# A change to a kernel

A Trainium2 kernel in raw Bass. Each change is traced through the code before it is run; then its result is given, and at the end why.

## The inputs

From the reference program:

~~~python
D_MODEL = 2048
BATCH = 1
SEQ = 1024
DEPTH = 1
DEC_BATCH = 8
DEC_SEQ = 16
PAST_LEN = 1024
CHUNK = 64
WINDOW = 128
WIN_CHUNKS = WINDOW // CHUNK
ATT_WIDTH = D_MODEL // 2
GLA_WIDTH = D_MODEL - ATT_WIDTH
HEAD_DIM = 64
N_HEADS = ATT_WIDTH // HEAD_DIM
N_KV = 4
GQA_REP = N_HEADS // N_KV
N_GLA = 4
GLA_DV = GLA_WIDTH // N_GLA
GLA_DK = GLA_DV // 2
GLA_KW = N_GLA * GLA_DK
GATE_RANK = 16
GATE_TAU = 16.0
EPS = 1e-6
ATT_SCALE = HEAD_DIM ** -0.5
ATT_CACHE = min(WINDOW, PAST_LEN)
IN_SIZES = (ATT_WIDTH, N_KV * HEAD_DIM, N_KV * HEAD_DIM, ATT_WIDTH,
            GLA_KW, GLA_KW, GLA_WIDTH, GLA_WIDTH, GATE_RANK)
IN_TOTAL = sum(IN_SIZES)
SPLITS = tuple(int(s) for s in np.cumsum(IN_SIZES)[:-1])
kernel_name = "hymba_swa_sink_gla_streaming_step"
_drawn_inputs = setup_inputs
def setup_inputs(seed: int = 0) -> dict:
    key = jax.random.key(seed)
    ks = jax.random.split(key, 16)
    f32 = jnp.float32
    nrm = jax.random.normal
    return {
        "x_prompt": nrm(ks[0], (BATCH, SEQ, D_MODEL), f32),
        "x_sample": nrm(ks[1], (DEC_BATCH, DEC_SEQ, D_MODEL), f32),
        "cache_k": nrm(ks[2], (DEPTH, DEC_BATCH, ATT_CACHE, N_KV, HEAD_DIM), f32),
        "cache_v": nrm(ks[3], (DEPTH, DEC_BATCH, ATT_CACHE, N_KV, HEAD_DIM), f32),
        "state_gla": nrm(ks[4], (DEPTH, DEC_BATCH, N_GLA, GLA_DK, GLA_DV), f32) * 0.5,
        "norm_g": 1.0 + 0.02 * nrm(ks[5], (DEPTH, D_MODEL), f32),
        "w_in": nrm(ks[6], (DEPTH, D_MODEL, IN_TOTAL), f32) * D_MODEL ** -0.5,
        "w_gate_up": nrm(ks[7], (DEPTH, GATE_RANK, GLA_KW), f32) * GATE_RANK ** -0.5,
        "b_gate": 0.1 * nrm(ks[8], (DEPTH, GLA_KW), f32),
        "q_norm_g": 1.0 + 0.02 * nrm(ks[9], (DEPTH, HEAD_DIM), f32),
        "k_norm_g": 1.0 + 0.02 * nrm(ks[10], (DEPTH, HEAD_DIM), f32),
        "sinks": 0.5 * nrm(ks[11], (DEPTH, N_HEADS), f32),
        "gla_norm_g": 1.0 + 0.02 * nrm(ks[12], (DEPTH, GLA_DV), f32),
        "w_out": nrm(ks[13], (DEPTH, ATT_WIDTH + GLA_WIDTH, D_MODEL), f32) * (ATT_WIDTH + GLA_WIDTH) ** -0.5,
    }
def setup_inputs(seed=0):
    import zlib
    import numpy as np
    out = dict(_drawn_inputs(seed))
    spreads = {}
    factors = {'q_norm_g': 64.0, 'sinks': 64.0, 'gla_norm_g': 23.926}
    for name, (base, spread) in spreads.items():
        noise = np.random.default_rng([zlib.crc32(name.encode()), seed]).standard_normal(out[name].shape)
        drawn = base * np.exp(spread * noise) if base else spread * noise
        out[name] = __import__('jax').numpy.asarray(drawn.astype(out[name].dtype))
    for name, factor in factors.items():
        out[name] = (out[name] * factor).astype(out[name].dtype)
    return out
~~~

## The kernel

This version passes the check below. Parts that the changes do not touch are left out, as marked.

~~~python
from contextlib import ExitStack
import concourse.bass as bass
from concourse import mybir
P = 128
D_MODEL = 2048
SEQ = 1024
DEC_BATCH = 8
DEC_SEQ = 16
CACHE = 128
HEAD_DIM = 64
N_HEADS = 16
N_KV = 4
GQA = N_HEADS // N_KV
N_GLA = 4
# ... lines 15 to 17 left out
TAU = 16.0
# ... lines 19 to 22 left out
NTP = SEQ // P
# ... lines 24 to 42 left out
LEVELS = (64, 32, 16, 8, 4, 2, 1)
DEC_LEVELS = (8, 4, 2, 1)
# ... lines 45 to 54 left out
M_DIAG = len(LEVELS) * 256
M_SCAN = M_DIAG + 4 * P
M_SCAN_DEC = M_SCAN + 4 * P
M_ALL = M_SCAN_DEC + 4 * P
MASKED = -1.0e30
def project(nc, sem, dram):
    (x_p, x_s, cache_k, cache_v, state, norm_g, w_in, w_up, b_gate, qg, kg, sinks, gla_g, consts, tables,
     win_kp, win_vp, gla_p, win_ks, win_vs, gla_s, h_t, o_t, w_out, y_p, y_s) = dram
    with ExitStack() as ctx:
# ... lines 64 to 71 left out
        work = sb("work", [P, 9216])
        sq_parts = sb("sq_parts", [P, 2 * TN + P], F32R)
        consts_sb = sb("consts_sb", [P, C_MASK0])
        tables_sb = sb("tables_sb", [P, M_ALL], U8)
        w_up_sb = sb("w_up_sb", [LRR + 1, N_GLA * DK])
# ... lines 77 to 97 left out
        banks = [ctx.enter_context(nc.psum_tensor(f"p1_{i}", [P, 512], F32)) for i in range(8)]
# ... lines 99 to 101 left out
        ub = banks[3:8]
# ... lines 103 to 169 left out
        sb_pt = sem("sb_pt")
        sb_s = sem("sb_s")
        sb_w = sem("sb_w")
        sb_xc = sem("sb_xc")
        sb_xt = sem("sb_xt")
        sd_ds = sem("sd_ds")
        sd_gp = sem("sd_gp")
        sd_in = [sem(f"sd_in{i}") for i in range(2)]
        sd_k = sem("sd_k")
        sd_out = [sem(f"sd_out{i}") for i in range(2)]
        sd_q = sem("sd_q")
        sd_up = sem("sd_up")
        sl_a = sem("sl_a")
        sl_b = sem("sl_b")
# ... lines 184 to 190 stand in the diff
        sl_gt = sem("sl_gt")
        sl_ini = sem("sl_ini")
        sl_k = sem("sl_k")
        sl_kt = sem("sl_kt")
        sl_ktok = sem("sl_ktok")
        sl_la = sem("sl_la")
        sl_log = sem("sl_log")
        sl_lr = sem("sl_lr")
        sl_o = sem("sl_o")
        sl_og = sem("sl_og")
        sl_on = sem("sl_on")
        sl_p = sem("sl_p")
        sl_q = sem("sl_q")
        sl_rs = sem("sl_rs")
# ... lines 205 to 210 left out
        sl_vtr = sem("sl_vtr")
        sl_zz = sem("sl_zz")
# ... lines 213 to 247 left out
        def w_raw(j, k, n):
            buf = first_raw if type(j) is int and j == 0 else raw
# ... lines 250 to 253 left out
        def _(sp):
# ... lines 255 to 265 left out
            for half in range(2):
                rows = slice(half * HEAD_DIM, half * HEAD_DIM + HEAD_DIM)
# ... lines 268 to 277 left out
            for half in range(2):
                for gp in range(2):
                    for r in range(GQA):
                        rows = slice(half * HEAD_DIM + r * DEC_SEQ, half * HEAD_DIM + r * DEC_SEQ + DEC_SEQ)
# ... lines 282 to 284 left out
            def load_w(j, col, n):
                for q in range(4):
                    if type(j) is int and j == 1:
# ... lines 288 to 291 left out
            def out_loads():
# ... lines 293 to 304 left out
                def load_pieces(first, last):
                    for p, (q, n, i) in list(enumerate(pieces()))[first:last]:
# ... lines 307 to 316 left out
                for half in range(2):
                    sp.wait_ge(sd_out[half], 16 * N_GLA)
# ... lines 319 to 332 left out
                for g in range(NGRP):
                    for k in range(4 if g == 0 else 0, KT):
# ... lines 335 to 341 left out
                        if piece_after(g, k) is not None:
# ... lines 343 to 347 left out
            def store_item(j, row, n_rows, gates=None):
                for n in range(NG):
# ... lines 350 to 352 left out
                    if gates is None:
# ... lines 354 to 419 left out
        bank_s, bank_t, bank_o = ub[0:2], ub[2:4], ub[4]
        def attend_pe(pe, t, later=0):
            def values():
                pe.wait_ge(sa_v, 16 * t + 16)
                for kt in range(2):
                    for c in range(2):
                        mm = pe.transpose(bank_t[0][:, kt * 256 + c * P:kt * 256 + c * P + P],
                                          a_v[:, c, kt * P:kt * P + P], ident)
                mm.then_inc(sa_vtr, 1)
            def scores(g):
# ... lines 430 to 432 left out
                for half in range(2):
                    rows = slice(half * HEAD_DIM, half * HEAD_DIM + HEAD_DIM)
# ... lines 435 to 438 left out
            def turn(g):
# ... lines 440 to 446 left out
            def outputs(pair):
                pe.wait_ge(sa_pt, 8 * t + (4 * pair + 5))
                pe.wait_ge(sa_out, 2 * t + (pair + 1))
                for kt in range(2):
                    for half in range(2):
                        g = 2 * pair + half
# ... lines 453 to 456 left out
            def at(*stages):
                return lambda: [f(*a) for f, *a in stages]
            stages = {1: at((values,), (scores, 0)), 7: at((scores, 1)), 15: at((turn, 0)), 17: at((scores, 2)),
                      19: at((turn, 1)), 24: at((outputs, 0)), 26: at((scores, 3)), 28: at((turn, 2)),
                      41: at((turn, 3)), 46: at((outputs, 1))}
            return {step + later * (46 - step) // 45: stage for step, stage in stages.items()}
        class attend_act:
            def __init__(self, act):
                self.act = act
            def load(self, t):
                act = self.act
                if type(t) is int and t == 1:
# ... lines 469 to 487 left out
            def exps(self, t, g):
# ... lines 489 to 491 left out
                act.activation(a_es[i], a_sk[i], ACT.Exp).then_inc(sa_e, 1)
                for r in range(GQA):
                    act.activation(a_p[i][:, r, :], a_p[i][:, r, :], ACT.Exp, bias=a_neg[i][:, r:r + 1],
                                   accum_out=a_sum[i][:, r:r + 1]).then_inc(sa_e, 1)
            def copy_probs(self, t, g):
                act = self.act
                if not (type(t) is int and 2 * t + g // 2 == 0):
                    act.wait_ge(sa_o, 2 * t + g // 2)
                for kt in range(2):
                    act.wait_ge(sa_t, 8 * t + (2 * g + kt + 1))
                    act.activation(a_pt[g % 2][:, kt, :], bank_t[kt][:, :], ACT.Copy).then_inc(sa_pt, 1)
            def copy_out(self, t, pair):
                act = self.act
                act.wait_ge(sa_o, 2 * t + (pair + 1))
                act.wait_ge(sa_st, 64 * t + 32 * pair + 16)
                act.activation(a_o, bank_o[:, :], ACT.Copy).then_inc(sa_out, 1)
                act.wait_ge(sa_out, 2 * t + (pair + 2))
                for half in range(2):
                    row = (2 * pair + half) * 256
# ... lines 511 to 513 left out
            def tile(self, t):
                def part_0():
                    self.act.wait_ge(sa_vtr, t + 1)
                    self.act.activation(a_vtok, bank_t[0][:, :].rearrange("p (k n) -> p k n", k=2), ACT.Copy)\
# ... lines 518 to 522 left out
                def part_1():
# ... lines 524 to 527 left out
                    if not (type(t) is int and t == NTP - 1):
# ... lines 529 to 533 left out
        class attend_dve:
# ... lines 535 to 540 left out
            def shift(self, t, g):
# ... lines 542 to 544 left out
                if not (type(t) is int and 4 * t + g < 2):
                    dve.wait_ge(sa_t, 8 * t + (2 * g - 2))
                for r in (0, 2, 1, 3):
                    h = GQA * g + r
                    if r < 2:
                        dve.wait_ge(sa_s, 8 * t + (2 * g + r + 1))
                        dve.nop(nofuse=True)
                    dve.tensor_tensor_reduce(
                        out=a_p[i][:, r, :], in0=bank_s[r % 2][:, (r // 2) * 256:(r // 2) * 256 + 256],
                        in1=a_mask[:, 0, :], scale=1.0, scalar=sink_row[:, h:h + 1], op0=ALU.add, op1=ALU.max,
                        accum_out=a_mx[i][:, r:r + 1]).then_inc(sa_max, 1)
                dve.wait_ge(sa_max, 16 * t + (4 * g + 5))
                dve.tensor_scalar(a_neg[i], a_mx[i], -1.0, None, ALU.mult).then_inc(sa_dv, 1)
                dve.wait_ge(sa_dv, 4 * t + (g + 1))
                dve.tensor_tensor(a_sk[i], sink_row[:, GQA * g:GQA * g + GQA], a_neg[i], ALU.add).then_inc(sa_neg, 1)
            def divide(self, t, g):
# ... lines 561 to 567 left out
                for r in range(GQA):
                    dve.tensor_scalar(a_p[i][:, r, :], a_p[i][:, r, :], a_den[i][:, r:r + 1], None, ALU.mult)\
# ... lines 570 to 581 left out
                    self.dve.tensor_copy(a_mask[:, 0, :], a_mask[:, 1, :]).then_inc(sa_mk, 1)
                    self.divide(t, 3)
                return part_0, part_1, part_2
        def four(x):
            return x.rearrange("p (h n) -> p h n", h=N_GLA)
        l_q, l_k = work[:, 0:512], work[:, 512:1024]
        l_v = work[:, 1024:2048]
        l_vtok = work[:, 2048:3072]
        l_b = work[:, 3072:3584]
        l_e = [work[:, 3584:4096], work[:, 4096:4608]]
        l_z = [work[:, 4608:5120], work[:, 5120:5632]]
        l_att = work[:, 5632:6144]
        l_qe = work[:, 6144:6656]
        l_ktok = work[:, 6656:7168]
# ... lines 596 to 606 stand in the diff
                pe.wait_ge(sl_lr, 16 * t + 16)
                pe.wait_ge(sl_up, 4 * t + 1)
                for h in range(N_GLA):
                    mm = pe.matmul(ub[0][:, h * P:h * P + P], w_up_sb[:, h * P:h * P + P], lr[:, :],
                                   start=True, stop=True)
                mm.then_inc(sl_log, 1)
            def values():
                pe.wait_ge(sl_v, 16 * t + 16)
                pe.wait_ge(sl_on, 4 * t + 1)
                for c in range(8):
# ... lines 617 to 636 stand in the diff
                if i == 1:
# ... lines 638 to 643 stand in the diff
                                   start=True, stop=True)
                mm.then_inc(sl_p, 1)
            def outputs():
                pe.wait_ge(sl_cp, len(LEVELS) * t + len(levels))
                pe.wait_ge(sl_dcp, t + 1)
                pe.wait_ge(sl_vtok, 2 * t + 2)
                for h in range(N_GLA):
                    hs = slice(h * P, h * P + P)
                    out = ub[1 + h // 2][:, (h % 2) * DV:(h % 2) * DV + DV]
                    pe.matmul(out, l_att[:, hs], l_vtok[:, h * DV:h * DV + DV], start=True, stop=False)
                    mm = pe.matmul(out, l_qe[:, hs], l_s[:, h * DV:h * DV + DV], start=False, stop=True)
                    if h % 2:
                        mm.then_inc(sl_o, 1)
                pe.wait_ge(sl_ktok, t + 1)
                for h in range(N_GLA):
                    hs = slice(h * P, h * P + P)
                    mm = pe.matmul(ub[4 * (h // 2)][:, (h % 2) * DV:(h % 2) * DV + DV], l_ktok[:, hs],
                                   l_vtok[:, h * DV:h * DV + DV], start=True, stop=True)
                    if h % 2:
                        mm.then_inc(sl_ds, 1)
            def turn(decoded=False):
                if not decoded:
                    pe.wait_ge(sl_up, 4 * t + 5)
                for c in range(8):
                    if c % 2 == 0:
                        pe.wait_ge(sl_on, 4 * t + (c // 2 + 2))
# ... lines 670 to 679 stand in the diff
                stages[step] = lambda i=i: level(i)
            return stages
        class linear_act:
            def __init__(self, act):
                self.act = act
            def load_lr(self, t):
                self.act.dma_start(lr[0:LRR, :], h_t[LR0:LR0 + LRR, ds(t * P + PAD, P)]).then_inc(sl_lr, 16)
            def load(self, t):
                act = self.act
                cols = ds(t * P + PAD, P)
                act.dma_start(four(l_q), h_t[GQ0:GK0, cols].rearrange("(c p) n -> p c n", p=P)).then_inc(sl_q, 16)
                act.dma_start(four(l_k), h_t[GK0:GV0, cols].rearrange("(c p) n -> p c n", p=P)).then_inc(sl_k, 16)
            def load_v(self, t):
                act = self.act
                if type(t) is int and t == 0:
# ... lines 695 to 697 left out
                act.dma_start(l_v.rearrange("p (c n) -> p c n", c=8),
# ... lines 699 to 707 left out
                act.sem_inc(sl_og, 1)
            def exp(self, t, i, out, in_, scale):
                self.act.activation(out, in_, ACT.Exp, scale=scale / TAU).then_inc(sl_ex, 1)
            def gates(self, t):
                act = self.act
                act.preload_act_table_set("natural_log_exp_and_others")
                act.wait_ge(sl_log, t + 1)
                act.activation(l_e[0], ub[0][:, :], ACT.Abs).then_inc(sl_a, 1)
                act.wait_ge(sl_a, 3 * t + 1)
                act.activation(l_e[0], l_e[0], ACT.Exp, scale=-1.0).then_inc(sl_a, 1)
                act.wait_ge(sl_a, 3 * t + 2)
                act.activation(l_e[0], l_e[0], ACT.Ln, bias=1.0).then_inc(sl_a, 1)
            def values(self, t):
                act = self.act
# ... lines 722 to 727 stand in the diff
                self.exp(t, 0, l_e[0], l_b, 1.0)
                n = DEC_SEQ if dec else P
                act.activation(l_eb[:, 0:4 * P // n], l_b.rearrange("p (m n) -> p m n", n=n)[:, :, n - 1],
                               ACT.Exp, scale=1.0 / TAU).then_inc(sl_eb, 1)
                act.wait_ge(sl_d, (NZ - 1) * t + 1)
                self.exp(t, 1, l_e[1], l_e[1], -1.0)
            def keys(self, t):
                self.act.wait_ge(sl_kt, t + 1)
                self.act.activation(l_ktok, ub[3][:, :], ACT.Copy).then_inc(sl_ktok, 1)
# ... lines 737 to 743 stand in the diff
                for h in range(N_GLA):
                    act.wait_ge(sl_o, 2 * t + (h // 2 + 1))
                    act.activation(l_o[:, h * DV:h * DV + DV], ub[1 + h // 2][:, (h % 2) * DV:(h % 2) * DV + DV],
                                   ACT.Square, accum_out=l_ss[:, h:h + 1]).then_inc(sl_sq, 1)
            def leave(self, t):
                act = self.act
                act.wait_ge(sl_st, 16 * t + 16)
                og = l_og.rearrange("p (h e n) -> p h e n", e=2, n=P)
                for i in range(2):
                    act.wait_ge(sl_gt, 2 * t + (i + 1))
                    bank = ub[3 + i][:, :].rearrange("p (h e n) -> p h e n", e=2, n=P)
                    for e in range(2):
                        act.activation(og[:, 2 * i:2 * i + 2, e, :], bank[:, :, e, :], ACT.Copy,
                                       scale=gn_col[:, e:e + 1]).then_inc(sl_og, 1)
                act.wait_ge(sl_og, 4 * t + 5)
                act.dma_start(o_t[D_MODEL // 2:D_MODEL, ds(t * P, P)].rearrange("(c p) n -> p c n", p=P),
                              l_og.rearrange("p (c n) -> p c n", c=8)).then_inc(sl_st, 16)
            def tile(self, t):
                def part_0():
                    self.gates(t)
                    self.load_lr(t + 1)
                    if not (type(t) is int and t == 0):
                        self.leave(t - 1)
                    self.load_v(t)
                    self.decays(t)
                    self.level(t, 0, LEVELS[0])
                    self.keys(t)
                    for i in range(1, 4):
                        self.level(t, i, LEVELS[i])
                def part_1():
                    self.values(t)
                    for i in range(4, 7):
                        self.level(t, i, LEVELS[i])
                def part_2():
                    self.act.wait_ge(sl_zz, NZ * t + NZ)
                    self.load(t + 1)
                    self.squares(t)
                return part_0, part_1, part_2
        class linear_dve:
            def __init__(self, dve):
                self.dve = dve
            def first(self):
                dve = self.dve
                dve.wait_ge(sb_w, 16 * 5)
                dve.memset(l_s, 0.0).then_inc(sl_ini, 1)
                dve.memset(l_att, 0.0).then_inc(sl_ini, 1)
                dve.memset(lr[:, :], 1.0).then_inc(sl_ini, 1)
# ... lines 791 to 801 stand in the diff
                dve.scalar_tensor_tensor(out=l_e[1], in0=ub[0][:, :], scalar=0.0, in1=l_e[0], op0=ALU.min,
                                         op1=ALU.subtract).then_inc(sl_la, 1)
                dve.wait_ge(sl_la, t + 1)
# ... lines 805 to 811 stand in the diff
                dve.wait_ge(sl_ex, NZ * t + 2)
                dve.wait_ge(sl_k, 16 * t + 16)
                dve.tensor_tensor(l_z[0], l_k, l_e[1], ALU.mult).then_inc(sl_zz, 1)
            def level(self, t, i, s):
                dve = self.dve
                dve.wait_ge(sl_ex, NZ * t + (i + 3))
                if i == 1:
# ... lines 819 to 836 stand in the diff
            def variance(self, t):
                dve = self.dve
                dve.wait_ge(sl_sq, 4 * t + 4)
                dve.tensor_scalar(l_var, l_ss, 1.0 / DV, EPS, ALU.mult, ALU.add).then_inc(sl_var, 1)
            def scale_out(self, t):
                dve = self.dve
                dve.wait_ge(sl_rs, t + 1)
                for h in range(N_GLA):
                    dve.tensor_scalar(l_o[:, h * DV:h * DV + DV],
                                      ub[1 + h // 2][:, (h % 2) * DV:(h % 2) * DV + DV],
                                      l_rstd[:, h:h + 1], None, ALU.mult).then_inc(sl_on, 1)
            def state(self, t):
                dve = self.dve
                dve.wait_ge(sl_eb, t + 1)
                for h in range(N_GLA):
                    dve.wait_ge(sl_ds, 2 * t + (h // 2 + 1))
                    sh = l_s[:, h * DV:h * DV + DV]
                    dve.scalar_tensor_tensor(out=sh, in0=sh, scalar=l_eb[:, h:h + 1],
                                             in1=ub[4 * (h // 2)][:, (h % 2) * DV:(h % 2) * DV + DV],
                                             op0=ALU.mult, op1=ALU.add).then_inc(sl_up, 1)
            def tile(self, t):
                def part_0():
                    self.gates(t)
                    self.level(t, 0, LEVELS[0])
                    for i in range(1, 4):
                        self.level(t, i, LEVELS[i])
                        self.take(t, i - 1, LEVELS[i - 1])
                def part_1():
                    for i in range(4, 7):
                        self.level(t, i, LEVELS[i])
                        self.take(t, i - 1, LEVELS[i - 1])
                def part_2():
                    self.take(t, 6, LEVELS[6])
# ... lines 870 to 873 left out
        def linear_pool(pool, t, levels, n):
            pool.wait_ge(sl_b, t + 1)
            for i, (n, at) in enumerate([(n, n - 1)] + [(2 * s, s - 1) for s in levels]):
                if i:
                    pool.wait_ge(sl_zz, NZ * t + i)
                b = l_b.rearrange("p (m n) -> p m n", n=n)
                pool.tensor_tensor(l_e[(i + 1) % 2].rearrange("p (m n) -> p m n", n=n), b,
                                   b[:, :, at:at + 1].to_broadcast([P, 4 * P // n, n]), ALU.subtract)\
                    .then_inc(sl_d, 1)
        def linear_rstd(pool, t):
            pool.wait_ge(sl_var, t + 1)
            pool.tensor_tensor(l_rstd, l_var, mhalf[:, 0:1].to_broadcast([P, N_GLA]), ALU.pow).then_inc(sl_rs, 1)
        T = NTP
        HALF = DEC_BATCH // 2
        d_s = [work[:, 0:1024], work[:, 4608:5632]]
        d_q = work[:, 3584:4608]
        d_q_own = work[:, 3584:4736].rearrange("p (s m) -> p s m", m=P + DEC_SEQ)[:, :, 0:DEC_SEQ]
        d_k = l_v
        d_bank = ub[3:5]
        class decode_pe:
# ... lines 894 to 901 stand in the diff
            def half(self, h, half):
                pe = self.pe
                out = ub[1 + h // 2][:, (h % 2) * DV:(h % 2) * DV + DV]
                vh = l_vtok[:, h * DV:h * DV + DV]
                if half == 0:
                    pe.wait_ge(sl_cp, len(LEVELS) * T + len(DEC_LEVELS))
                    pe.wait_ge(sl_dcp, T + 1)
                    pe.wait_ge(sl_vtok, 2 * T + 2)
                    pe.wait_ge(sd_q, h + 2)
                    pe.matmul(out, l_att[:, h * P:h * P + P], vh, start=True, stop=False)
                pe.wait_ge(sd_in[half], 16 * (h + 1))
                for i in range(HALF):
                    s = half * HALF + i
                    mm = pe.matmul(out, d_q[:, s * P:s * P + P], d_s[half][:, i * DV:i * DV + DV],
# ... lines 916 to 927 left out
            def out(self):
                def turn():
                    self.pe.wait_ge(sd_up, DEC_BATCH * N_GLA)
                    linear_stages(self.pe, T)[-1](decoded=True)
                return {24: turn}
        class decode_act:
            def __init__(self, act, lin):
                self.act, self.lin = act, lin
# ... lines 936 to 938 left out
                    .then_inc(sd_in[half], 16)
            def store(self, h, half):
                self.act.wait_ge(sd_up, DEC_BATCH * h + HALF * half + HALF)
                self.act.dma_start(gla_s[half * HALF:half * HALF + HALF, h].rearrange("s d e -> d s e"),
                                   d_s[half].rearrange("p (s e) -> p s e", s=HALF)).then_inc(sd_out[half], 16)
            def levels(self):
                act, lin = self.act, self.lin
                def part_0():
                    lin.gates(T)
                    lin.leave(T - 1)
                    lin.load_v(T)
                    act.wait_ge(sl_up, 4 * NTP + 1)
                    act.dma_start(gla_p.rearrange("h d e -> d h e"), l_s.rearrange("p (h e) -> p h e", h=N_GLA))\
                       .then_inc(sd_gp, 16)
# ... lines 953 to 962 stand in the diff
                    self.load(0, 1)
                return part_0, part_1, lambda: None
            def head(self, h):
                def part_0():
                    if h:
                        self.act.wait_ge(sd_out[1], 16 * h)
                        self.load(h, 1)
                def part_2():
                    self.store(h, 1)
                    if h + 1 < N_GLA:
                        self.act.wait_ge(sd_out[0], 16 * (h + 1))
                        self.load(h + 1, 0)
                return part_0, lambda: self.store(h, 0), part_2
            def out(self):
                def part_0():
                    act = self.act
                    act.wait_ge(sd_ds, 4 * N_GLA)
                    for h in range(N_GLA):
                        act.activation(l_o[:, h * DV:h * DV + DV],
                                       ub[1 + h // 2][:, (h % 2) * DV:(h % 2) * DV + DV],
                                       ACT.Square, accum_out=l_ss[:, h:h + 1]).then_inc(sl_sq, 1)
                return part_0, lambda: self.lin.leave(T), lambda: None
            def end(self):
                for half in range(2):
                    self.act.wait_ge(sd_out[half], 16 * N_GLA)
                self.act.wait_ge(sd_gp, 16)
                self.act.wait_ge(sl_st, 16 * (NT + 1))
        class decode_dve:
            def __init__(self, dve, lin):
                self.dve, self.lin = dve, lin
            def levels(self):
                dve, lin = self.dve, self.lin
                def part_0():
                    dve.wait_ge(sl_o, 2 * NTP)
                    dve.memset(l_att, 0.0).then_inc(sl_ini, 1)
                    dve.wait_ge(sl_ini, 4)
                    lin.gates(T, dec=True)
                    lin.level(T, 0, DEC_LEVELS[0])
                    for i in range(1, len(DEC_LEVELS)):
                        lin.level(T, i, DEC_LEVELS[i])
                        lin.take(T, i - 1, DEC_LEVELS[i - 1])
                def part_1():
                    lin.take(T, len(DEC_LEVELS) - 1, DEC_LEVELS[-1])
                    dve.memset(d_q, 0.0).then_inc(sd_q, 1)
                return part_0, part_1, lambda: None
            def head(self, h):
                dve = self.dve
                def part_0():
                    if h:
                        dve.wait_ge(sd_ds, 4 * h)
                    else:
                        dve.wait_ge(sd_q, 1)
                        dve.wait_ge(sl_ktok, T + 1)
                        dve.wait_ge(sl_vtok, 2 * T + 2)
                        dve.wait_ge(sl_eb, T + 1)
                    dve.tensor_copy(d_q_own, l_qe[:, h * P:h * P + P].rearrange("p (s n) -> p s n", n=DEC_SEQ))\
                       .then_inc(sd_q, 1)
                    for s in range(DEC_BATCH):
                        ins = dve.tensor_scalar(d_k[:, s * P:s * P + P], l_ktok[:, h * P:h * P + P],
                                                seq_col[:, s:s + 1], None, ALU.mult)
                    ins.then_inc(sd_k, 1)
                return part_0, lambda: self.update(h, 0), lambda: self.update(h, 1)
            def update(self, h, half):
                dve = self.dve
                for i in range(HALF):
# ... lines 1028 to 1030 left out
                    dve.scalar_tensor_tensor(out=sh, in0=sh, scalar=l_eb[:, m:m + 1],
                                             in1=d_bank[i // 2][:, (i % 2) * DV:(i % 2) * DV + DV],
                                             op0=ALU.mult, op1=ALU.add).then_inc(sd_up, 1)
            def out(self):
                def part_0():
                    self.lin.variance(T)
                    self.lin.scale_out(T)
# ... lines 1038 to 1056 left out
        kb, vb, sb_, pb, nb = ub
        ob = sb_
        def cached_pe(pe, b, first=False):
            def exports():
                pe.wait_ge(sb_in, 16 * 8)
                pe.wait_ge(sa_out, 2 * NTP + 1)
                for i, x in enumerate((b_kp, b_vp, b_kn, b_vn)):
                    for c in range(2):
                        mm = pe.transpose(ub[i][:, c * P:c * P + P], x[:, c, :], ident)
                    mm.then_inc(sb_xt, 1)
            def keys():
# ... lines 1068 to 1074 left out
            def scores():
                pe.wait_ge(sb_ks, b + 1)
                pe.nop(nofuse=True)
                for gp in range(2):
                    for half in range(2):
                        rows = slice(half * HEAD_DIM, half * HEAD_DIM + HEAD_DIM)
# ... lines 1081 to 1083 left out
            def turn():
# ... lines 1085 to 1091 left out
            def outputs():
                pe.wait_ge(sb_cv, 16 * b + 16)
                pe.wait_ge(sb_pc, 2 * b + 2)
                for g in range(N_KV):
                    cols = slice((g // 2) * P + (g % 2) * HEAD_DIM, (g // 2) * P + (g % 2) * HEAD_DIM + HEAD_DIM)
                    dims = slice(g * HEAD_DIM, g * HEAD_DIM + HEAD_DIM)
# ... lines 1098 to 1100 left out
            def first_keys():
                exports()
                pe.wait_ge(sb_xc, 4)
                keys()
            return {12: first_keys if first else keys, 20: scores, 32: turn, 42: outputs}
        class cached_act:
# ... lines 1107 to 1111 left out
            def first(self):
# ... lines 1113 to 1126 left out
                for i in range(4):
                    act.wait_ge(sb_xt, i + 1)
                    act.activation(b_ex[i], ub[i][:, 0:256], ACT.Copy).then_inc(sb_xc, 1)
# ... lines 1130 to 1134 left out
            def sequence(self, b):
                act = self.act
                more = not (type(b) is int and b == DEC_BATCH - 1)
                def part_0():
                    act.wait_ge(sb_kt, b + 1)
                    act.activation(b_ks[:, :, 0:CACHE], kb[:, 0:256].rearrange("p (g n) -> p g n", g=2), ACT.Copy)
                    act.activation(b_vnew, vb[0:DEC_SEQ, 0:256], ACT.Copy).then_inc(sb_ks, 1)
# ... lines 1142 to 1144 left out
                    act.activation(b_es, b_sk, ACT.Exp)
                    for gp in range(2):
                        act.activation(b_p[:, gp, :], sb_[:, gp * KEYS:gp * KEYS + KEYS], ACT.Exp,
                                       bias=b_neg[:, gp:gp + 1], accum_out=b_sum[:, gp:gp + 1]).then_inc(sb_e, 1)
                    act.wait_ge(sb_pt, 2 * b + 1)
                    act.activation(b_ptc, pb[:, 0:256], ACT.Copy).then_inc(sb_pc, 1)
                    act.wait_ge(sb_pt, 2 * b + 2)
                    act.activation(b_ptn, nb[0:DEC_SEQ, 0:256], ACT.Copy).then_inc(sb_pc, 1)
                    act.wait_ge(sb_av, b + 2)
                    act.activation(b_o[:, :, ds(b * DEC_SEQ, DEC_SEQ)],
                                   ob[0:HEAD_DIM, 0:256].rearrange("p (h n) -> p h n", h=N_HEADS), ACT.Copy)\
# ... lines 1156 to 1159 left out
            def last(self):
                self.act.wait_ge(sb_oc, DEC_BATCH)
                self.act.dma_start(o_t[0:D_MODEL // 2, SEQ:TOK].rearrange("(h d) n -> d h n", d=HEAD_DIM), b_o)\
                    .then_inc(sb_w, 16)
                self.act.wait_ge(sb_w, 16 * 5)
        class cached_dve:
# ... lines 1166 to 1170 left out
            def sequence(self, b):
                dve = self.dve
                def part_0():
# ... lines 1174 to 1184 left out
                    dve.tensor_scalar(b_neg, b_mn, -1.0, None, ALU.mult).then_inc(sb_dv, 1)
                    dve.wait_ge(sb_dv, 5 * b + 3)
                    dve.tensor_tensor(b_sk, sink_dec[:, :], b_neg, ALU.add).then_inc(sb_neg, 1)
                def part_1():
# ... lines 1189 to 1193 left out
                    for gp in range(2):
                        dve.tensor_scalar(b_p[:, gp, :], b_p[:, gp, :], b_den[:, gp:gp + 1], None, ALU.mult)\
# ... lines 1196 to 1198 left out
        def _(pool):
# ... lines 1200 to 1209 left out
            pool.tensor_copy(tables_sb[:, :], work[:, 2 * D_MODEL:2 * D_MODEL + M_ALL]).then_inc(s_tables, 1)
# ... lines 1211 to 1215 left out
            with pool.Fori(J_GLA, J_LEV) as j:
                linear_pool(pool, j - J_GLA, LEVELS, P)
                split(pool, j + 1)
                linear_rstd(pool, j - J_GLA)
            linear_pool(pool, T, DEC_LEVELS, DEC_SEQ)
            with pool.Fori(J_LEV + 1, J_LEV + 2 + N_GLA) as j:
                split(pool, j)
            linear_rstd(pool, T)
            with pool.Fori(J_LEV + 2 + N_GLA, 1 + N_ITEMS) as j:
                split(pool, j)
        @block.scalar
        def _(act):
# ... lines 1228 to 1230 left out
            def high_halves(t):
                for b in range(4):
                    act.wait_ge(s_xt, 4 * t + (b + 5))
                    act.activation(x_hi[:, 4 * b:4 * b + 4, t * P:t * P + P],
                                   xt_bank[b][:, :].rearrange("p (k n) -> p k n", k=4), ACT.Copy)\
# ... lines 1236 to 1250 left out
            def item_norm_b(j, n):
# ... lines 1252 to 1255 left out
                act.activation(sq_hi, tmp_a, ACT.Copy).then_inc(s_sqhi, 1)
# ... lines 1257 to 1297 left out
            cached.last()
# ... lines 1299 to 1304 left out
            item_late(J_LEV, item_silu, item_silu, decode.levels())
            for h in range(N_GLA):
                item(J_LEV + 1 + h, item_silu, item_silu, decode.head(h))
            item(J_LEV + 1 + N_GLA, item_silu, item_silu, decode.out())
            with act.Fori(J_LEV + 2 + N_GLA, 1 + N_ITEMS) as j:
                item(j, item_silu, item_silu)
            def high(first, last):
                for p, (q, n, i) in list(enumerate(pieces()))[first:last]:
# ... lines 1313 to 1317 left out
                    act.activation(x_hi[:, 4 * q + 2 * i:4 * q + 2 * i + 2, n * TN:n * TN + TN],
                                   piece_sb[:, p % SLOTS, :, :], ACT.Copy).then_inc(t_mhi, 1)
            def high_w(g, k):
# ... lines 1321 to 1326 left out
                act.activation(o_hi[k % 4], o_raw[k % 4], ACT.Copy).then_inc(t_whi, 1)
# ... lines 1328 to 1334 left out
            for g in range(NGRP):
                for k in range(4 if g == 0 else 0, KT):
                    high_w(g, k)
                    if piece_after(g, k) is not None:
                        high(piece_after(g, k), piece_after(g, k) + 1)
        @block.tensor
        def _(pe):
# ... lines 1342 to 1350 left out
            def item(j, cols, norm=False, norm_before=False, stages={}):
                for n in range(NG):
                    group(j, n, cols, norm, norm_before, stages)
            def group(j, n, cols, norm=False, norm_before=False, stages={}, ks=range(KT)):
                pe.wait_ge(s_staged, NG * j + (n + 1))
                for k in ks:
                    if n * KT + k in stages:
                        stages[n * KT + k]()
# ... lines 1359 to 1364 left out
                    tok = slice(n * TN, n * TN + TN)
# ... lines 1366 to 1395 left out
            group(0, NG - 1, P, stages={(NG - 1) * KT + 7: lambda: sum_squares(0, 0),
# ... lines 1397 to 1403 left out
            item(J_ATT, P, stages=attend_pe(pe, 0))
            with pe.Fori(J_ATT + 1, J_DEC) as j:
                item(j, P, stages=attend_pe(pe, j - J_ATT))
            item(J_DEC, P, stages=cached_pe(pe, 0, True))
            with pe.Fori(J_DEC + 1, J_GLA) as j:
                item(j, P, stages=cached_pe(pe, j - J_DEC))
            item(J_GLA, P, stages=linear_pe(pe, 0, True))
            with pe.Fori(J_GLA + 1, J_GLA + NTP) as j:
                item(j, P, stages=linear_pe(pe, j - J_GLA))
            decode = decode_pe(pe)
            item(J_LEV, P, stages=decode.levels())
            for h in range(N_GLA):
                item(J_LEV + 1 + h, P, stages=decode.head(h))
            item(J_LEV + 1 + N_GLA, P, stages=decode.out())
            with pe.Fori(J_LEV + 2 + N_GLA, 1 + N_ITEMS) as j:
                item(j, P)
            pe.wait_ge(sl_og, 4 * NT + 1)
            def out_chunk(n, g, parity):
                out = [banks[(3 + 3 * parity + t) % 8][:, 0:WCH] for t in range(NG)]
                tok = [slice(n * TN + t * P, n * TN + t * P + P) for t in range(NG)]
                for k in range(KT):
# ... lines 1425 to 1433 left out
                    for t in range(NG):
# ... lines 1435 to 1437 left out
                        elif k == KT - 1:
# ... lines 1439 to 1444 left out
        def _(dve):
# ... lines 1446 to 1454 left out
            def variance(t):
                dve.wait_ge(s_ss, t + 1)
                dve.tensor_scalar(var[:, :], ss[:, t % 2:t % 2 + 1], 1.0 / D_MODEL, EPS, ALU.mult, ALU.add)\
# ... lines 1458 to 1460 left out
            for t in range(NT):
                dve.wait_ge(s_rstd, t + 1)
                dve.scalar_tensor_tensor(out=x_buf[t % 3], in0=x_buf[t % 3], scalar=rstd[:, 0:1],
                                         in1=g_row, op0=ALU.mult, op1=ALU.mult).then_inc(s_xn, 1)
# ... lines 1465 to 1474 left out
            dve.tensor_scalar(gq_col[:, 0:1], gq_col[:, 0:1], HEAD_DIM ** -0.5, None, ALU.mult)\
# ... lines 1476 to 1478 left out
            def staging_free(j, n):
                if not (type(j) is int and j == 0):
                    dve.wait_ge(s_store[n], 16 * j)
            def done(ins):
                ins.then_inc(s_staged, 1)
# ... lines 1484 to 1487 left out
            def scaled(j, n):
                wait_acc(dve, j, n)
                staging_free(j, n)
                done(dve.tensor_scalar(stage[n], acc[n][:, 0:TN], DK ** -0.5, None, ALU.mult))
            def normed(which):
                def run(j, n):
# ... lines 1494 to 1496 left out
                    dve.tensor_scalar(tmp_b, ss_bank[:, 0:TN], 1.0 / HEAD_DIM, EPS, ALU.mult, ALU.add)\
# ... lines 1498 to 1502 left out
                    done(dve.scalar_tensor_tensor(out=stage[n], in0=acc[n][:, 0:TN],
                                                  scalar=gq_col[:, which:which + 1], in1=stage[n],
                                                  op0=ALU.mult, op1=ALU.mult))
                return run
            def gated(prompt_only):
                def run(j, n):
# ... lines 1509 to 1514 left out
                    done(dve.tensor_tensor(stage[n][:, 0:m], stage[n][:, 0:m], tmp_silu[n][:, 0:m], ALU.mult))
# ... lines 1516 to 1564 left out
            item_late(J_LEV, silu, silu_g, decode.levels())
            for h in range(N_GLA):
                item(J_LEV + 1 + h, silu_g, silu_g, decode.head(h))
            item(J_LEV + 1 + N_GLA, silu_g, silu_g, decode.out())
            with dve.Fori(J_LEV + 2 + N_GLA, 1 + N_ITEMS) as j:
                item(j, silu_g, silu_g)
            def low(first, last):
                for p, (q, n, i) in list(enumerate(pieces()))[first:last]:
                    k = 4 * q + 2 * i
                    piece = piece_sb[:, p % SLOTS, :, :]
                    if is_gated_late(q, n):
                        dve.wait_ge(t_dec, 16)
                        dve.wait_ge(t_piece[p % SLOTS], 16 * (p // SLOTS) + 16)
                        dve.tensor_tensor(piece[:, :, TN - P:TN], piece[:, :, TN - P:TN],
                                          o_dec[:, k - KT // 2:k - KT // 2 + 2, :], ALU.mult).then_inc(t_mul, 1)
                    dve.wait_ge(t_mhi, p + 1)
                    m = (slice(None), slice(k, k + 2), slice(n * TN, n * TN + TN))
# ... lines 1582 to 1604 left out
            for g in range(NGRP):
                for k in range(4 if g == 0 else 0, KT):
# ... lines 1607 to 1610 left out
                    if piece_after(g, k) is not None:
# ... lines 1612 to 1622 left out
        def sem(name):
            return ctx.enter_context(nc.semaphore(name))
# ... lines 1625 to 1629 left out
def shape_constants():
# ... lines 1631 to 1635 left out
    mask = np.zeros((P, 2 * P), np.float32)
    mask[:CHUNK, 3 * CHUNK:] = MASKED
    mask[CHUNK:, :CHUNK] = MASKED
    c[:, C_MASK:] = mask
    mask = mask.copy()
    mask[:, :P] = MASKED
    c[:, C_MASK0:C_MASK] = mask
    m = np.zeros((P, M_ALL), np.float32)
    for i, s in enumerate(LEVELS):
        n = P // (2 * s)
        pairs = np.kron(np.eye(n), np.concatenate([np.ones((s, s)), np.zeros((s, s))]))
        m[:, i * 256:i * 256 + 256] = np.tile(pairs, (1, N_GLA))
    m[:, M_DIAG:M_SCAN] = np.tile(np.eye(P), (1, N_GLA))
# ... lines 1649 to 1653 left out
_OUTS = [(1, SEQ, D_MODEL), (DEC_BATCH, DEC_SEQ, D_MODEL),
         (1, 1, CACHE, N_KV, HEAD_DIM), (1, 1, CACHE, N_KV, HEAD_DIM), (1, 1, N_GLA, DK, DV),
         (1, DEC_BATCH, CACHE, N_KV, HEAD_DIM), (1, DEC_BATCH, CACHE, N_KV, HEAD_DIM),
         (1, DEC_BATCH, N_GLA, DK, DV)]
# ... lines 1658 to 1674 left out
~~~

## The check

Each version is built for the chip and then run in the instruction-level simulator with its race detector on. The run must end, and the outputs must be finite and agree with the reference within bounds. A version can fail by a data race, a semaphore race, a deadlock, NaN or inf, wrong values, a read of memory that it has not written, or a refusal by the build. The simulator fills memory that was never written with NaN and refuses most reads of bytes that still belong to an earlier tile. The race detector takes semaphore waits and drains, with what follows from them, as order. Queue order serves between TensorE's matmuls and transposes, except in the row-tile case below; on another engine it does not order a compute instruction's write after an earlier compute instruction's read, whatever the distance. It also counts as data races, when nothing orders them, two engines on one PSUM bank and 32-partition quadrant, reads included; two matmuls from different row tiles of one tiling mode into one bank and quadrant; and two Pool instructions in which different Q7 cores both read or both write the same 16 partitions, the cores being counted from each operand's start partition. A wait on an engine's compute instruction covers its earlier compute instructions. Most reads of SBUF or PSUM bytes last written under another tensor's name are refused, padding included.

## Change 1, to the kernel above

~~~diff
--- before.py
+++ after.py
@@ -184,7 +184,7 @@
         sl_cp = sem("sl_cp")
         sl_d = sem("sl_d")
         sl_dcp = sem("sl_dcp")
-        sl_dg = sem("sl_dg")
+        sl_qc = sem("sl_qc")
         sl_ds = sem("sl_ds")
         sl_eb = sem("sl_eb")
         sl_ex = sem("sl_ex")
@@ -596,11 +596,15 @@
         l_s = work[:, 7168:8192]
         l_og = work[:, 8192:9216]
         l_o = l_v
+        QW = P + P // 2
+        l_qz = l_v[:, 0:N_GLA * QW].rearrange("p (h n) -> p h n", h=N_GLA)
         l_eb = small[:, 40:72]
         l_ss, l_var, l_rstd = small[:, 76:80], small[:, 80:84], small[:, 84:88]
         NZ = 2 + len(LEVELS)
         def halves(x, s):
             return x.rearrange("p (n two s) -> p n two s", two=2, s=s)
+        def last_bank(i, pair):
+            return ub[4 - i % 2] if pair else ub[0]
         def linear_stages(pe, t, dec=False):
             levels = DEC_LEVELS if dec else LEVELS
             def logits():
@@ -617,20 +621,20 @@
                     mm = pe.transpose(ub[1 + c // 4][:, (c % 4) * P:(c % 4) * P + P], l_v[:, c * P:c * P + P], ident)
                     if c % 4 == 3:
                         mm.then_inc(sl_vtr, 1)
-            def diagonal():
-                pe.wait_ge(sl_q, 16 * t + 16)
-                pe.wait_ge(sl_k, 16 * t + 16)
-                pe.wait_ge(sl_la, t + 1)
-                for h in range(N_GLA):
-                    hs = slice(h * P, h * P + P)
-                    mm = pe.matmul(ub[0][:, hs], l_k[:, hs], l_q[:, hs], start=True, stop=True)
-                mm.then_inc(sl_dg, 1)
             def keys():
                 pe.wait_ge(sl_zz, NZ * t + 2)
                 pe.wait_ge(sl_og, 4 * t + 1)
                 for h in range(N_GLA):
                     mm = pe.transpose(ub[3][:, h * P:h * P + P], l_z[0][:, h * P:h * P + P], ident)
                 mm.then_inc(sl_kt, 1)
+            def last(i):
+                pe.wait_ge(sl_k, 16 * t + 16)
+                pe.wait_ge(sl_qc, t + 1)
+                pe.wait_ge(sl_la, t + 1)
+                for h in range(N_GLA):
+                    mm = pe.matmul(last_bank(i, h // 2)[:, (h % 2) * QW:(h % 2) * QW + QW], l_k[:, h * P:h * P + P],
+                                   l_qz[:, h, :], start=True, stop=True)
+                mm.then_inc(sl_p, 1)
             def level(i):
                 s = levels[i]
                 pe.wait_ge(sl_zz, NZ * t + (i + 3))
@@ -638,6 +642,9 @@
                     pe.wait_ge(sl_ktok, t + 1)
                 if i >= 2:
                     pe.wait_ge(sl_cp, len(LEVELS) * t + (i - 1))
+                if i == len(levels) - 1:
+                    last(i)
+                    return
                 for h in range(N_GLA):
                     z = l_z[(i + 1) % 2][:, h * P:h * P + P]
                     mm = pe.matmul(ub[4 - i % 2][:, h * 64:h * 64 + 64], z, halves(z, s)[:, :, 1, :],
@@ -670,10 +677,10 @@
                     mm = pe.transpose(ub[3 + c // 4][:, (c % 4) * P:(c % 4) * P + P], l_o[:, c * P:c * P + P], ident)
                     if c % 4 == 3:
                         mm.then_inc(sl_gt, 1)
-            return logits, values, diagonal, keys, level, outputs, turn
+            return logits, values, keys, level, outputs, turn
         def linear_pe(pe, t, first=False):
-            logits, values, diagonal, keys, level, outputs, _ = linear_stages(pe, t)
-            stages = {6: logits, 14: diagonal, 22: keys, 30: values, 47: outputs}
+            logits, values, keys, level, outputs, _ = linear_stages(pe, t)
+            stages = {6: logits, 22: keys, 30: values, 47: outputs}
             if not first:
                 stages[9] = linear_stages(pe, t - 1)[-1]
             for i, step in enumerate((23, 25, 28, 32, 35, 38, 42)):
@@ -722,6 +729,8 @@
                 for i in range(2):
                     act.wait_ge(sl_vtr, 2 * t + (i + 1))
                     act.activation(l_vtok[:, i * 512:i * 512 + 512], ub[1 + i][:, :], ACT.Copy).then_inc(sl_vtok, 1)
+                act.wait_ge(sl_q, 16 * t + 16)
+                act.activation(l_qz[:, :, 0:P], four(l_q), ACT.Copy).then_inc(sl_qc, 1)
             def decays(self, t, dec=False):
                 act = self.act
                 act.wait_ge(sl_b, t + 1)
@@ -737,7 +746,8 @@
             def level(self, t, i, s):
                 self.act.wait_ge(sl_d, (NZ - 1) * t + (i + 2))
                 e = halves(l_e[i % 2], s)
-                self.act.activation(e[:, :, 0, :], e[:, :, 0, :], ACT.Exp, scale=-1.0 / TAU)
+                if s > 1:
+                    self.act.activation(e[:, :, 0, :], e[:, :, 0, :], ACT.Exp, scale=-1.0 / TAU)
                 self.exp(t, i + 2, e[:, :, 1, :], e[:, :, 1, :], 1.0)
             def squares(self, t):
                 act = self.act
@@ -791,11 +801,6 @@
                 dve.wait_ge(sl_ini, 3)
                 dve.sem_inc(sl_up, 1)
                 dve.sem_inc(sl_on, 1)
-            def copy_diagonal(self, t):
-                dve = self.dve
-                dve.wait_ge(sl_dg, t + 1)
-                dve.nop(nofuse=True)
-                dve.copy_predicated(l_att, tables_sb[:, M_DIAG:M_DIAG + 512], ub[0][:, :]).then_inc(sl_dcp, 1)
             def gates(self, t, dec=False):
                 dve = self.dve
                 dve.wait_ge(sl_a, 3 * t + 3)
@@ -805,7 +810,6 @@
                 m = M_SCAN_DEC if dec else M_SCAN
                 dve.tensor_tensor_scan(l_b, tables_sb[:, m:m + 512], l_e[1], 0.0, ALU.mult, ALU.add)\
                    .then_inc(sl_b, 1)
-                self.copy_diagonal(t)
                 dve.wait_ge(sl_ex, NZ * t + 1)
                 dve.wait_ge(sl_q, 16 * t + 16)
                 dve.tensor_tensor(l_qe, l_q, l_e[0], ALU.mult).then_inc(sl_zz, 1)
@@ -819,18 +823,43 @@
                     dve.wait_ge(sl_kt, t + 1)
                 if i >= 2:
                     dve.wait_ge(sl_p, len(LEVELS) * t + (i - 1))
+                if s == 1:
+                    dve.wait_ge(sl_vtr, 2 * t + 2)
+                    odd = [x.rearrange("p (h n two) -> p h n two", h=N_GLA, two=2)[:, :, :, 1] for x in (l_q, l_e[i % 2])]
+                    dve.tensor_tensor(l_qz[:, :, P:QW], odd[0], odd[1], ALU.mult).then_inc(sl_zz, 1)
+                    return
                 z, e, q, k = (halves(x, s) for x in (l_z[(i + 1) % 2], l_e[i % 2], l_q, l_k))
                 dve.tensor_tensor(z[:, :, 0, :], k[:, :, 0, :], e[:, :, 0, :], ALU.mult)
                 dve.tensor_tensor(z[:, :, 1, :], q[:, :, 1, :], e[:, :, 1, :], ALU.mult).then_inc(sl_zz, 1)
+            def take_last(self, t, i, m):
+                dve = self.dve
+                for pair in range(2):
+                    att = l_att[:, pair * 256:pair * 256 + 256]
+                    bank = last_bank(i, pair)[:, 0:2 * QW].rearrange("p (h n) -> p h n", h=2)
+                    ins = dve.copy_predicated(att.rearrange("p (h n two) -> p h n two", h=2, two=2)[:, :, :, 1],
+                                              tables_sb[:, m + pair * P:m + pair * P + P]
+                                              .rearrange("p (h n) -> p h n", h=2), bank[:, :, P:QW])
+                ins.then_inc(sl_cp, 1)
+                dve.wait_ge(sl_cp, len(LEVELS) * t + (i + 1))
+                for pair in range(2):
+                    att = l_att[:, pair * 256:pair * 256 + 256]
+                    bank = last_bank(i, pair)[:, 0:2 * QW].rearrange("p (h n) -> p h n", h=2)
+                    mask = tables_sb[:, M_DIAG + pair * 256:M_DIAG + pair * 256 + 256]
+                    ins = dve.copy_predicated(att.rearrange("p (h n) -> p h n", h=2),
+                                              mask.rearrange("p (h n) -> p h n", h=2), bank[:, :, 0:P])
+                ins.then_inc(sl_dcp, 1)
             def take(self, t, i, s):
                 dve = self.dve
                 if i:
                     dve.wait_ge(sl_cp, len(LEVELS) * t + i)
-                else:
-                    dve.wait_ge(sl_dcp, t + 1)
+                elif not (type(t) is int and t == 0):
+                    dve.wait_ge(sl_dcp, t)
                 dve.wait_ge(sl_p, len(LEVELS) * t + (i + 1))
                 dve.nop(nofuse=True)
                 m = LEVELS.index(s) * 256
+                if s == 1:
+                    self.take_last(t, i, m)
+                    return
                 dve.copy_predicated(halves(l_att, s)[:, :, 1, :],
                                     tables_sb[:, m:m + 256].rearrange("p (n s) -> p n s", s=s),
                                     ub[4 - i % 2][:, 0:256].rearrange("p (n s) -> p n s", s=s)).then_inc(sl_cp, 1)
@@ -894,8 +923,8 @@
             def __init__(self, pe):
                 self.pe = pe
             def levels(self):
-                logits, values, diagonal, keys, level, _, _ = linear_stages(self.pe, T, dec=True)
-                stages = {3: logits, 6: linear_stages(self.pe, T - 1)[-1], 12: diagonal, 18: keys, 32: values}
+                logits, values, keys, level, _, _ = linear_stages(self.pe, T, dec=True)
+                stages = {3: logits, 6: linear_stages(self.pe, T - 1)[-1], 18: keys, 24: values}
                 for i, step in enumerate((20, 22, 25, 28)):
                     stages[step] = lambda i=i: level(i)
                 return stages
@@ -953,10 +982,11 @@
                     lin.decays(T, dec=True)
                     lin.level(T, 0, DEC_LEVELS[0])
                     lin.keys(T)
-                    for i in range(1, len(DEC_LEVELS)):
+                    for i in range(1, len(DEC_LEVELS) - 1):
                         lin.level(T, i, DEC_LEVELS[i])
+                    lin.values(T)
+                    lin.level(T, len(DEC_LEVELS) - 1, DEC_LEVELS[-1])
                 def part_1():
-                    lin.values(T)
                     act.wait_ge(sl_zz, NZ * T + 2 + len(DEC_LEVELS))
                     act.wait_ge(sl_p, len(LEVELS) * T + len(DEC_LEVELS))
                     self.load(0, 0)
~~~

### Trace

1. The hunks, in order.
 - Semaphore `sl_dg` is replaced by `sl_qc`.
 - `QW = 192`; `l_qz` is a view of `l_v[:, 0:768]`; `last_bank` gives `ub[0]` for heads 0-1 and `ub[4 - i % 2]` for heads 2-3.
 - PE stage `diagonal` goes; `last(i)` comes, reading `l_k` and `l_qz`.
 - `level` calls `last` at the final index; the stage tables drop `diagonal`.
 - ACT `values` adds a copy of `l_q` into `l_qz`, with `sl_qc`.
 - ACT `level` skips the even half at s = 1.
 - DVE loses `copy_diagonal`; `level` at s = 1 writes `l_qz[:, :, P:QW]`; `take_last` is new; `take(0)` waits `sl_dcp >= t`.
 - Decode: PE values move to step 24, and ACT `values(T)` moves ahead of the last level.

2. Is the algebra right? At s = 1 Pool subtracts `b` at index 0 of each pair, so the even entries are 0 and their exponential is 1. The plain `l_k` therefore replaces the scaled key. Odd entries become q·exp(b_odd − b_even). Mask block i = 6 is kron(eye(64), [1;0]): row 2n, column n, 64 columns a head. `take_last` takes 128 mask columns a pair, as [2, 64], against bank columns 128:192 of each 192. The diagonal takes 256 mask columns as [2, 128] against columns 0:128. Two heads fill 384 fp32 columns, inside one 512-column bank. The values hold.

3. Who writes `l_qz` before PE reads it? `act.activation(l_qz[:, :, 0:P], four(l_q), ACT.Copy).then_inc(sl_qc, 1)` fills columns 0:128 of each head, and the DVE product fills 128:192. `last` waits `sl_qc >= t + 1`, and `level` waits `sl_zz >= 9t + 9` first. Both parts are written.

4. Does `l_qz` overwrite live values? PE transposes of `l_v` raise `sl_vtr` to 2t+2. ACT waits for both increments before its copy, and DVE waits `sl_vtr, 2 * t + 2` before its write. Later `squares` writes `l_o`, the same bytes, after `sl_o`, which PE raises after `last`. The aliasing closes.

5. Banks. At t = 0, `last(6)` writes `ub[0]` and `ub[4]`. `ub[0]` held the logits; `sl_la >= 1` orders DVE's read, and DVE had waited `sl_a`, which covers ACT's read. `ub[4]` was read by take(4); level(6) waits `sl_cp >= 7t + 5`. In decode i = 3 uses `ub[3]`, last read by take(1), and the wait is `sl_cp >= 7T + 2`. `outputs` rewrites `ub[0]` and `ub[4]` after `sl_dcp >= t + 1`, which `take_last` raises on its final copy. No bank conflict appears.

6. `l_att` order. The diagonal copies wait `sl_cp >= 7t + 7` after the odd-column copies, so the write after write is ordered. take(0) of the next tile waits `sl_dcp >= t` and `sl_p >= 7t + 1`; the latter comes from PE after the previous `outputs`. For decode, the memset of `l_att` waits `sl_o >= 2 * NTP`. These counts agree.

7. The removed `sl_dg` wait also ordered DVE's `l_qe` write after PE's previous `outputs`. `state(t-1)` waits `sl_ds` to 2t, raised by PE after those reads, and `sl_a` follows `sl_log`, also a later PE matmul. That loss is covered.

8. Is the new ACT read of `l_q` safe against the next load? `part_2` has `self.act.wait_ge(sl_zz, NZ * t + NZ)` and then `self.load(t + 1)`. The ninth `sl_zz` of the tile comes from DVE's level 6, which waits `sl_ex >= 9t + 9`, an ACT instruction after the copy. A wait on it covers the copy, so `l_q` is ordered.

9. Is the new PE read of `l_k` safe against that same load? `load` writes `four(l_k)` by DMA with no wait of its own. Formerly PE read `l_k` in `diagonal`, and DVE waited `sl_dg` before later `sl_zz` increments, so `sl_zz = 9t + 9` implied that the read was over. Now `last` reads `l_k` only after `sl_zz >= 9t + 9`. At t = 0 DVE's level 6 brings `sl_zz` to 9. PE wakes and begins four matmuls on `l_k[:, h*P:...]`; ACT wakes on the same 9 and issues the DMA that overwrites `work[:, 512:1024]`. Nothing printed makes ACT wait for `sl_p` or `sl_o` between; `squares`, which waits `sl_o`, comes after `load`. At t = 3 the shared value is 36, and at t = 7 it is 72, again followed by `load(8)`.

10. Could an unprinted projection wait on ACT close this? It would have to be a wait, directly or through another engine, on PE beyond step 42, such as the accumulation of group 2, ahead of `part_2`. The ACT `item` body is left out. On DVE, `part_2` holds take(6), which PE's step 47 needs before group 2 can finish, so DVE's `part_2` must precede its own wait on group 2. The same three-part structure on ACT puts `part_2` ahead of group 2 as well, with at most group 1 (steps to 31) awaited. The printed lines supply no order against step 42.

11. Decode differs: ACT's `part_1` waits `sl_p >= 7T + 4` before `load(0, 0)`, which reuses `l_q` and `l_k`, so `last(3)` is over by then. That path is covered, unlike the prompt tiles.

12. Is there a cycle? DVE level 6 needs PE values at step 30, before step 42. In decode, values at 24 precede `last` at 28, and ACT's `values(T)` needs only `sl_vtr` and `sl_q`. ACT still increments `sl_ex` once per level. No deadlock shows.

13. Weighing: values, banks and counts hold. The moved read of `l_k` in `last` is unordered with the prefetch DMA of `load(t + 1)` in every prompt tile, since both start from the same `sl_zz` value. A data race on `l_k` is the forecast; the remaining doubt is the unprinted ACT item body.

Verdict before the run: it fails with a data race (chance of passing: 10 in 100).

### Result

The version failed with a data race.

~~~text
RaceCondition: Single-core race (core 0)
READ(work) without proper synchronization with prior op WRITE(work) that updates sl_k to 32, but this READ only waited on sl_k >= 16. The prior op is SDMA packets on HWDGE queue of Activation (qActDynamicHW) engines 0,1,2,3,4,5,6,7,8,9,10,11,12,13,14,15 (#102 on engine 0).
Prior Instruction I-2087 : ACT DMACopy out=[dt.float32@work_set+512:[[9216, 128], [128, 4], [1, 128]]] in=[dt.float32@h_t_set+3932416:[[1280, 128], [163840, 4], [1, 128]]] queue=qActDynamicHW mode=Copy oob_is_err=True cce_op=AluOpType.bypass single_packet=False ant_dge_precooked=True  update:S[sl_k]+=16
Current Instruction I-5232 :  PE Matmult wait:S[sl_la]>=1 out=[dt.float32@p1_3_set:[[512, 128], [1, 192]]] in=[dt.float32@work_set+1024:[[9216, 128], [1, 192]], dt.float32@work_set+512:[[9216, 128], [1, 128]]] start_tensor_calc=True stop_tensor_calc=True tile_size=(128, 128) tile_position=(0, 0) 
~~~

## Trying a fix

Step 9 found it: `load(1)` lifts `sl_k` to 32 by writing columns 512:1024, while `last(6)` at t = 0, waiting only for 16, reads head 0 of `l_k`. The prefetch must wait for `sl_p` 7t+7; step 11 covers decode.

~~~diff
--- before.py
+++ after.py
@@ -787,4 +787,5 @@
                 def part_2():
                     self.act.wait_ge(sl_zz, NZ * t + NZ)
+                    self.act.wait_ge(sl_p, len(LEVELS) * t + len(LEVELS))
                     self.load(t + 1)
                     self.squares(t)
~~~

Each prompt tile raises `sl_p` seven times, the last on the final matmul of `last`, so 7t+7 covers every `l_k` read. No cycle arises: `squares` in the same part already needs the later `sl_o`, and PE needs nothing from `load(t + 1)` before step 42. The retained `sl_zz` wait orders the `l_q` reads. The remaining risk is a second fault hidden by the first, in banks, decode or left-out lines. Chance of passing: 87 in 100.

The patched version passed the check.

The pass confirms that waiting for `sl_p` at 7t+7 before `load(t + 1)` is enough for the check, and that no second fault stood behind this one there; the patched version was not run on a chip. The patch cures the fault. It gives up the overlap of both loads with the last matmuls, though `last` does not read `l_q`; a wait between the two DMAs of `load` could hold back `l_k` alone.

## Why change 1 failed

A wait on the event that lets a read start does not order a write after that read. The rule is the check's: semaphore waits and drains make order between a DMA and TensorE.

A chip could be harmed: the Trainium skill's architecture page calls unsynchronised concurrent access to one memory a real hazard. Not run there.

The trace in hindsight. The forecast was right, and by the real cause. Step 9 decided it and holds; step 11 holds too, since the patched version leaves the decode loads as they were and passes. Step 10 rested on the left-out ACT item body; the result settles that no such wait orders the pair in tile 0. The later prompt tiles, 36 and 72, are not reported by the message, but the same lines serve them.

To carry over. When a change moves a read of a reloaded buffer to a later stage, check that the next load is ordered after the end of that read, directly or through other waits, and not merely after the event that lets the read start.
